# A change to a kernel

A Trainium2 kernel in raw Bass. Each change is traced through the code before it is run; then its result is given, and at the end why.

## The inputs

From the reference program:

~~~python
D_MODEL = 1024
BATCH = 1
SEQ = 512
DEPTH = 1
CHUNK = 64
N_META = 16
Q_BLOCK = 128
HEAD_DIM = 64
ROPE_DIM = HEAD_DIM // 4
ROPE_THETA = 500000.0
SB_HEADS = 8
DSA_HEADS = 8
KV_LATENT = 128
NOPE_DIM = HEAD_DIM - ROPE_DIM
IDX_HEADS = 8
IDX_DIM = 64
TOPK_MAX = 256
N_GROUPS = 4
EXP_PER_GROUP = 8
N_EXPERTS = N_GROUPS * EXP_PER_GROUP
TOP_E = 2
D_EXPERT = 512
EXPERT_BLOCK = 128
NORM_EPS = 1e-6
SB_W = SB_HEADS * HEAD_DIM
DSA_W = DSA_HEADS * HEAD_DIM
SPLITS = (SB_W, SB_W, SB_W, DSA_W, KV_LATENT, ROPE_DIM, IDX_HEADS * IDX_DIM, IDX_DIM, IDX_HEADS, D_MODEL, D_MODEL)
IN_WIDTH = 3 * SB_W + DSA_W + KV_LATENT + ROPE_DIM + IDX_HEADS * IDX_DIM + IDX_DIM + IDX_HEADS + 2 * D_MODEL
D_MIX = D_MODEL
CONV_CH = D_MIX // 2
CONV_GROUPS = 8
CONV_K = 3
N_HEADS = 8
N_KV_HEADS = 2
ATTN_WIDTH = N_HEADS * HEAD_DIM
KV_WIDTH = N_KV_HEADS * HEAD_DIM
IN_WIDTH_2 = 3 * CONV_CH + ATTN_WIDTH + 2 * KV_WIDTH
WINDOW = 128
BLOCK = 128
N_BUCKETS = 32
MAX_DISTANCE = 128
def setup_inputs(seed=0):
    out = dict(first_inputs(seed))
    for name, value in second_inputs(seed + 1).items():
        if name != "x":
            out[name + "_2"] = value
    return out
def setup_inputs(seed=0):
    import zlib
    import numpy as np
    out = dict(_drawn_inputs(seed))
    spreads = {}
    factors = {'b_group': 2.943,
     'b_router': 2.982,
     'q_norm_g_2': 4.786,
     'k_norm_g_2': 4.656,
     'sinks_2': 200.0}
    for name, (base, spread) in spreads.items():
        noise = np.random.default_rng([zlib.crc32(name.encode()), seed]).standard_normal(out[name].shape)
        drawn = base * np.exp(spread * noise) if base else spread * noise
        out[name] = jnp.asarray(drawn.astype(out[name].dtype))
    for name, factor in factors.items():
        out[name] = (out[name] * factor).astype(out[name].dtype)
    return out
~~~

## The kernel

This version passes the check below. Parts that the changes do not touch are left out, as marked.

~~~python
import numpy as np
import concourse.bass as bass
from concourse import mybir
from concourse.alu_op_type import AluOpType as ALU
from contextlib import ExitStack
from functools import partial
F32 = mybir.dt.float32
F32R = mybir.dt.float32r
U32 = mybir.dt.uint32
I32 = mybir.dt.int32
F16 = mybir.dt.float16
ACT = mybir.ActivationFunctionType
# ... lines 13 to 20 left out
        self.sem, self.by, self.n, self.at, self.total = sem, by, 0, {}, None
# ... lines 22 to 40 left out
    def then_inc(self, sem, value):
        return self
# ... lines 43 to 47 left out
    def wait_ge(self, sem, value):
        if value > self.seen.get(id(sem), 0):
            self.seen[id(sem)] = value
            if not self.counting:
                self.eng.wait_ge(sem, value)
# ... lines 53 to 88 left out
ARENA = 53200
RING = 4096
O_TEMP = 16384
# ... lines 92 to 103 left out
class Stage:
    def __init__(self, counter, name, engines):
        has = engines.split()
        self.pe = counter(name + "_pe") if "pe" in has else None
        self.ac = counter(name + "_act") if "ac" in has else None
        self.dv = counter(name + "_dve") if "dv" in has else None
        self.po = counter(name + "_pool") if "po" in has else None
# ... lines 111 to 120 left out
def build(nc, A, ctx):
    with nc.sbuf_tensor("arena", [128, ARENA], F32) as AR:
# ... lines 123 to 131 left out
    def alias(off, words):
        if (off, words) not in names:
            with ExitStack() as before:
                if off:
                    before.enter_context(nc.sbuf_tensor(f"before_{off}_{words}", [128, off], F32))
                with nc.sbuf_tensor(f"rounded_{off}_{words}", [128, words], F32R) as r:
# ... lines 138 to 141 left out
    def at(off, n):
        return AR[:, off:off + n]
    def at3(off, a, b):
        return AR[:, off:off + a * b].rearrange("p (a b) -> p a b", a=a)
    def short(off, n):
        return AR[:, off:off + n // 2].bitcast(F16)
# ... lines 148 to 171 left out
    o = O_TEMP
# ... lines 173 to 194 left out
    SQ = at3(O_TEMP + 8 * TK, 8, TK)
# ... lines 196 to 210 left out
    d_index_rows, d_query_rows = dma_counter("index_rows"), dma_counter("query_rows")
# ... lines 212 to 214 left out
        sp.dma_start(out=at(off, src.shape[1] if len(src.shape) == 2 else 4096), in_=src).then_inc(*ring[slot](*name))
    FULL, XONLY = halves(TK), [(0, T)]
    def inputs_sp(sp):
        sp.dma_start(out=MT, in_=A["metaT"]).then_inc(*d_gain())
        sp.dma_start(out=VEC, in_=A["vec"]).then_inc(*d_gain())
# ... lines 220 to 222 left out
        sp.dma_start(out=at(0, 1024), in_=A["wp1"][0][:, 0:1024]).then_inc(*d_block())
        sp.dma_start(out=CST[:, 0:C_ONE], in_=A["cst"][:, 0:C_ONE]).then_inc(*d_in())
        sp.dma_start(out=CST[:, C_NEG:C_N], in_=A["cst"][:, C_NEG:C_N]).then_inc(*d_in())
        sp.dma_start(out=at(1024, 3072), in_=A["wp1"][0][:, 1024:4096]).then_inc(*ring[0]("wp1", 0))
        fetch(sp, 1, RING, A["wp1"][1], "wp1", 1)
        sp.dma_start(out=COS, in_=A["cos"]).then_inc(*d_tab())
        sp.dma_start(out=SIN, in_=A["sin"]).then_inc(*d_tab())
        sp.dma_start(out=WUK, in_=A["wukT"]).then_inc(*d_tab())
        sp.dma_start(out=WUV, in_=A["wuv"]).then_inc(*d_tab())
# ... lines 232 to 258 left out
    def norm1_dv(dv):
# ... lines 260 to 265 left out
        for k in range(8):
            dv.wait_ge(*N1.ac["upper", k])
            dv.scalar_tensor_tensor(u_part(k, 1), XT[:, k, :], gain(k), u_part(k, 0).bitcast(F32), ALU.mult, ALU.subtract).then_inc(
                *N1.dv("lower", k))
# ... lines 270 to 307 left out
    def proj_sp(sp):
        sp.wait_ge(*P.dv["split", 3])
        fetch(sp, 0, 0, A["wp1"][2], "wp1", 2)
        sp.wait_ge(*P.dv["split", 7])
        fetch(sp, 1, RING, A["wp1"][3], "wp1", 3)
        sp.wait_ge(*P.dv["split", 11])
# ... lines 314 to 317 left out
        sp.wait_ge(*P.dv["split", 15])
# ... lines 319 to 322 left out
        sp.wait_ge(*P.dv["split", 17])
# ... lines 324 to 330 left out
        sp.dma_start(out=KID[64:128, :], in_=KIX[0:64, :]).then_inc(*d_rot())
# ... lines 332 to 340 left out
    def split_upper(ac, i):
        raw, there = proj_raw(i)
        ac.wait_ge(*there)
        if i >= 3:
            ac.wait_ge(*P.pe["chunk", i - 3])
        ac.activation(parts(WSP1[i % 3], 8)[:, 0], raw, ACT.Copy).then_inc(*P.ac("split", i))
    def split_lower(dv, i):
        raw, there = proj_raw(i)
        v = parts(WSP1[i % 3], 8)
        dv.wait_ge(*there)
        dv.wait_ge(*P.ac["split", i])
        dv.tensor_tensor(v[:, 1], raw, v[:, 0].bitcast(F32), ALU.subtract).then_inc(*P.dv("split", i))
    def proj_pe(pe):
# ... lines 354 to 358 left out
        def project(j, b, hs, base):
            pe.wait_ge(*P.dv["split", j])
            claim(*range(b, b + len(hs)))
            w = parts(WSP1[j % 3], 8)
            for i, (a, n) in enumerate(hs):
                for k in range(8):
                    pe.wait_ge(*N1.dv["lower", k])
# ... lines 366 to 496 left out
            dv.tensor_tensor(t2, PS[:, b, :], si, ALU.mult).then_inc(*P.dv(name, "read"))
# ... lines 498 to 594 left out
    U_LO = [alias(O_TEMP + 2 * TK * y, 2 * TK)[:, :].rearrange("p (k t) -> p k t", k=2)[:, :, META:TK] for y in range(4)]
# ... lines 596 to 611 left out
    def gate_lower(po, i):
        for half in range(2):
            po.wait_ge(*D.ac["upper", i, half])
            po.tensor_tensor(gate_lo(i, half), gate_raw(i, half), GATE_HI[i % 3][half].bitcast(F32), ALU.subtract).then_inc(
                *D.po("lower", i, half))
# ... lines 617 to 693 left out
        ac.activation(e, e, ACT.Exp, scale=-1.0).then_inc(*S.ac())
        ac.wait_ge(*S.ac.now())
        ac.activation(e, e, ACT.Ln, bias=1.0).then_inc(*S.ac(*name))
# ... lines 697 to 742 left out
    def stick_dv(dv):
        for h in range(8):
# ... lines 745 to 752 left out
            if h in (1, 2, 3, 4):
                y = h - 1
                dv.wait_ge(*S.ac["u", y])
                dv.tensor_tensor(U_LO[y], UT[:, 2 * y:2 * y + 2, META:TK],
                                 U_HI[y].bitcast(F32), ALU.subtract).then_inc(*S.dv("u", y))
# ... lines 758 to 766 left out
        po.affine_select(out=x, in_=x, pattern=[[1, 128]], compare_op=ALU.is_gt, fill=0.0,
                         base=0, channel_multiplier=-1).then_inc(*S.po(*name))
# ... lines 769 to 781 left out
    OLAT = at3(O_TEMP + 8 * TK, 8, T)
    YB = QI
    o_va = O_TEMP + 8 * TK + 4 * TK + 4 * T
# ... lines 785 to 805 left out
        sp.dma_start(out=XT[:, :, META:TK], in_=A["xT"].rearrange("(k p) t -> p k t", p=128)).then_inc(*d_x2())
        wait_all(sp, D)
    def sparse_pe(pe):
# ... lines 809 to 814 left out
        def gate():
# ... lines 816 to 818 left out
            for k in range(8):
                pe.wait_ge(*D.po["lower", i, k // 4])
# ... lines 821 to 826 left out
        def index(n):
            nk, np_, w = keys_of(n)
            for j in range(4):
                for i in range(np_):
                    for x in range(2):
                        p0, b = 64 * x, 2 * x + i
                        claim(b)
                        ins = pe.matmul(PS[:, b, 0:w], QI[p0:p0 + 64, j, 128 * n:128 * n + 128],
                                        (KID if x else KIX)[p0:p0 + 64, i * w:i * w + w], True, True)
                        if i == np_ - 1:
                            ins.then_inc(*D.pe("index", n, 2 * j + x))
                        bank[b] = D.ac["index", n, 2 * j + x]
# ... lines 839 to 869 left out
        index(0)
        gate()
        gate()
        for n in range(4):
            if n < 3:
                index(n + 1)
# ... lines 876 to 889 left out
    def sparse_ac(ac):
# ... lines 891 to 898 left out
        def index(n):
            nk, np_, w = keys_of(n)
            for h in range(8):
                b = 2 * (h % 2)
                if n or h > 1:
                    ac.wait_ge(*(D.dv["score", n, h - 2] if h > 1 else D.dv["score", n - 1, h + 6]))
                ac.wait_ge(*D.pe["index", n, h])
                ac.activation(RS[h % 2][:, 0:nk].rearrange("p (a b) -> p a b", a=np_), PS[:, b:b + np_, 0:w], ACT.Relu).then_inc(
                    *D.ac("index", n, h))
        gate_upper(ac, 1)
        index(0)
# ... lines 910 to 912 left out
        before = None
        for n in range(4):
            nk, _, _ = keys_of(n)
            if n < 3:
                index(n + 1)
# ... lines 918 to 945 left out
    def sparse_dv(dv):
# ... lines 947 to 949 left out
        def scores(n):
            sc = SCM[n % 2]
            for h in range(8):
                dv.wait_ge(*D.ac["index", n, h])
# ... lines 954 to 981 left out
        before = None
# ... lines 983 to 1016 left out
    def sparse_po(po):
        made = [1]
        def lower(count):
# ... lines 1020 to 1023 left out
        lower(16)
        wait_all(po, D)
    U = Stage(counter, "up", "pe ac dv")
    o = O_TEMP + 8 * TK
    ZT = [at3(o + 1024 * i, 2, T) for i in range(2)]; o += 2048
    YR = [[alias(x + 2048 * i, 2048) for i in range(2)] for x in (O_TEMP, o)]; o += 4096
# ... lines 1030 to 1032 left out
    assert o_qi + 4 * T + 4096 <= O_TEMP + 21904
# ... lines 1034 to 1045 left out
    def rows_lower(dv, x, i):
        v = parts(YR[x][i], 2)
        dv.wait_ge(*U.ac["y", x, i])
        dv.tensor_tensor(v[:, 1], Y2[x][:, 2 * i:2 * i + 2, :], v[:, 0].bitcast(F32), ALU.subtract).then_inc(*U.dv("y", x, i))
    def split_up(ac, i):
        raw, there, kk = up_raw(i)
        ac.wait_ge(*there)
# ... lines 1053 to 1055 left out
    def split_rest(dv, i):
        raw, there, kk = up_raw(i)
        v = parts(WSPU[i % 4], kk)
        dv.wait_ge(*there)
        dv.wait_ge(*U.ac["w", i])
        dv.tensor_tensor(v[:, 1], raw, v[:, 0].bitcast(F32), ALU.subtract).then_inc(*U.dv("w", i))
# ... lines 1062 to 1064 left out
        sp.dma_start(out=WGR[:, :, 0:36], in_=A["wgr"].rearrange("p (k e) -> p k e", k=8)).then_inc(*d_rt())
        sp.dma_start(out=BGR, in_=A["bgr"]).then_inc(*d_rt())
        sp.dma_start(out=SNK, in_=A["snk"]).then_inc(*d_rt())
        sp.dma_start(out=RB8[0:32, :], in_=A["relb"]).then_inc(*d_rt())
        sp.dma_start(out=HOT[0:32, :], in_=A["hot"]).then_inc(*d_rt())
        sp.dma_start(out=GFF, in_=A["gffn"]).then_inc(*d_rt())
# ... lines 1071 to 1144 left out
    def up_dv(dv):
# ... lines 1146 to 1152 left out
        for m in range(4):
# ... lines 1154 to 1167 left out
            dv.tensor_tensor(v[:, 1], ZT[m % 2], v[:, 0].bitcast(F32), ALU.subtract).then_inc(*U.dv("zr", m))
# ... lines 1169 to 1181 left out
    o = O_TEMP + 2 * RING
# ... lines 1183 to 1238 left out
    PLACES = [(5, O_TEMP + RING), (4, O_TEMP), (1, RING), (7, o_free), (0, 0), (2, 2 * RING), (3, 3 * RING), (6, o_w2x), (8, o_utok)]
# ... lines 1240 to 1245 left out
        sp.dma_start(out=at(off, 4096), in_=A[MATS[i % 3]][i // 3].rearrange(ROWS_IN[i % 3], p=128)).then_inc(
            *ring[s]("expert", i))
# ... lines 1248 to 1268 left out
    def route_pe(pe):
# ... lines 1270 to 1296 left out
        ins.then_inc(*R.pe("index"))
# ... lines 1298 to 1325 left out
    def route_dv(dv):
# ... lines 1327 to 1388 left out
        dv.tensor_tensor(XD, XP, XD, ALU.subtract).then_inc(*R.dv())
# ... lines 1390 to 1405 left out
        dv.tensor_tensor(RBASE, rows, RTM, ALU.subtract).then_inc(*R.dv())
# ... lines 1407 to 1414 left out
        dv.wait_ge(*R.pe["index"])
# ... lines 1416 to 1422 left out
        for i in range(2):
            dv.tensor_copy(XI[64 * i:64 * i + 64, :].bitcast(U32), FILL[64 * i:64 * i + 64, i:32:2]).then_inc(
                *(R.dv("index") if i else R.dv()))
# ... lines 1426 to 1428 left out
        dv.tensor_copy(YI.bitcast(U32), FILL[:, NS:2 * NS]).then_inc(*R.dv("y index"))
# ... lines 1430 to 1433 left out
        dv.tensor_tensor(GF, EV[:, :, 1], EV[:, :, 0], ALU.subtract).then_inc(*R.dv("gap"))
# ... lines 1435 to 1453 left out
        po.indirect_dma_start(out=XR[g % 2], out_offset=None, in_=xu,
                              in_offset=bass.IndirectOffsetOnAxis(ap=XI[:, g:g + 1].bitcast(U32), axis=0),
                              bounds_check=T - 1, oob_is_err=False).then_inc(*d_x[g % 2]("x", g))
    def store_y(po, s, x, inc):
        po.indirect_dma_start(out=yb, out_offset=bass.IndirectOffsetOnAxis(ap=YI[:, s:s + 1].bitcast(U32), axis=0),
                              in_=YS[x], in_offset=None, bounds_check=4 * T + 127, oob_is_err=False).then_inc(*inc)
    def route_po(po):
# ... lines 1461 to 1466 left out
        po.wait_ge(*R.dv["index"])
# ... lines 1468 to 1748 left out
        sp.dma_start(out=rs, in_=RSC).then_inc(*d_bias("rs"))
# ... lines 1750 to 1759 left out
    o = O_TEMP
# ... lines 1761 to 1770 left out
    assert o >= O_TEMP + 16384
    BI = at3(o, 8, 256); o += 2048
    RSC = AR[0:8, o:o + 384]; o += 384
# ... lines 1774 to 1842 left out
    def final_dv(dv, ahead):
        def own():
            dv.wait_ge(*FN.dv.now())
        def rest(k):
            v = parts(HNR[k // 2], 2)
            dv.wait_ge(*F.ac["hn", k])
            dv.scalar_tensor_tensor(v[:, 1, k % 2, :], HNF[:, k, :], MOD[:, k:k + 1], v[:, 0, k % 2, :].bitcast(F32),
                                    ALU.add, ALU.subtract).then_inc(*F.dv("hn", k))
# ... lines 1851 to 1891 left out
    def splits_ac(ac):
        made = [0]
        def ahead(j):
            while made[0] < min(j, 26):
                i = made[0]
                made[0] += 1
                raw, there = mix_raw(i)
                ac.wait_ge(*there)
# ... lines 1900 to 1903 left out
    def splits_dv(dv):
        made = [0]
        def ahead(j):
            while made[0] < min(j, 26):
                i = made[0]
                made[0] += 1
                raw, there = mix_raw(i)
                v = parts(WSPF[i % 4], 8)
                dv.wait_ge(*there)
                dv.wait_ge(*F.ac["w", i])
                dv.tensor_tensor(v[:, 1], raw, v[:, 0].bitcast(F32), ALU.subtract).then_inc(*F.dv("w", i))
# ... lines 1915 to 1920 left out
    def mix_pe(pe):
        final_pe(pe)
        before = [None] * 8
# ... lines 1924 to 1926 left out
        def product(j, b, ks, rows, there):
            w = parts(WSPF[j % 4], 8)
            for k in ks:
                pe.wait_ge(*there(k))
# ... lines 1931 to 2041 left out
        def there(k):
            return F.dv["conv split", k // 2] if k < 4 else F.dv["y split", 3]
        def begin(i):
# ... lines 2045 to 2047 left out
            product(18 + i, b, (0, 1), rows, there)
        before[4:6] = [F.dv["uc", 3], F.dv["yc", 3]]
        before[3] = F.dv["score", 3]
# ... lines 2051 to 2058 left out
        before[0], before[1], before[2], before[6] = F.dv["mean", 3], F.dv["normed", 3], F.dv["normed", 3], F.ac["y square", 3]
        for i in range(8):
# ... lines 2061 to 2066 left out
            for k in ks:
                pe.wait_ge(*there(k))
# ... lines 2069 to 2077 left out
    def mix_ac(ac):
# ... lines 2079 to 2123 left out
        def normed(r):
            ac.wait_ge(*F.dv["normed", r])
            for y in range(2):
                ac.activation(parts(YZ[y], 2)[:, 0, :, 128 * r:128 * r + 128], YT2[:, 2 * y:2 * y + 2, 128 * r:128 * r + 128],
                              ACT.Copy).then_inc(*F.ac("y split", r, y))
        def conv_split(i):
# ... lines 2130 to 2134 left out
            ac.activation(parts(HCR[i], 2)[:, 0], YC[:, 2 * i:2 * i + 2, :], ACT.Copy).then_inc(*F.ac("conv split", i))
# ... lines 2136 to 2172 left out
    def mix_dv(dv):
# ... lines 2174 to 2239 left out
        def split(r):
            for y in range(2):
                v = parts(YZ[y], 2)[:, :, :, 128 * r:128 * r + 128]
                dv.wait_ge(*F.ac["y split", r, y])
                dv.tensor_tensor(v[:, 1], YT2[:, 2 * y:2 * y + 2, 128 * r:128 * r + 128], v[:, 0].bitcast(F32),
                                 ALU.subtract).then_inc(*(F.dv("y split", r) if y else F.dv()))
        def conv_split(i):
            v = parts(HCR[i], 2)
            dv.wait_ge(*F.ac["conv split", i])
            dv.tensor_tensor(v[:, 1], YC[:, 2 * i:2 * i + 2, :], v[:, 0].bitcast(F32), ALU.subtract).then_inc(
                *F.dv("conv split", i))
        dv.wait_ge(*d_bias.end())
        for i in range(12):
# ... lines 2253 to 2278 left out
            if i in SCALES:
                split(SCALES[i])
# ... lines 2281 to 2288 left out
        split(2)
        means(3)
        normed(3)
        split(3)
# ... lines 2293 to 2304 left out
    KEYS = at3(O_TEMP + 1536, 16, 128)
    xs = nc.dram_tensor("xs", [128, 8, 512], F32, kind="Internal").ap()
    hs = nc.dram_tensor("hs", [128, 8, 512], F32, kind="Internal").ap()
    DT, SMALL_T = 320, 64
    gd = nc.dram_tensor("gd", [128, 32, DT, 4], F32, kind="Internal").ap()
    o = O_TEMP + 1536
# ... lines 2311 to 2315 left out
    assert o <= 2 * O_TEMP
    o = 2 * O_TEMP
# ... lines 2318 to 2363 left out
    PARTS16 = short(OW + 4640, 2 * DT).rearrange("p (s t) -> p s t", s=2)
# ... lines 2365 to 2368 left out
    FH = [alias(O_TEMP + 9216 + 1024 * k, 1024) for k in range(5)] + [alias(O_EQ + 1024 * k, 1024) for k in range(3)]
    WQH = [alias(O_TEMP, 1024), alias(O_EQ + 3072, 1024)]
    o = O_TEMP + 9216 + 5 * 1024
    FU = [o, 0, 2048, 2 * RING, 2 * RING + 2048, RING, RING + 2048, 0]
    assert o + 2048 <= 2 * O_TEMP
    FUH = [alias(x, 1024) for x in FU]
    FUL = [alias(x + 1024, 1024) for x in FU]
    FP = [at(3 * RING + DT * i, DT) for i in range(8)]
# ... lines 2377 to 2379 left out
    def query_rows(k):
        return FH[k][:, :].rearrange("p (s t) -> p s t", s=2)
# ... lines 2382 to 2399 left out
        sp.dma_start(out=KEYS, in_=A["keysT"]).then_inc(*d_keys())
# ... lines 2401 to 2403 left out
        sp.dma_start(out=xs, in_=X).then_inc(*d_xs("xs"))
        sp.dma_start(out=hs, in_=H2).then_inc(*d_xs("hs"))
# ... lines 2406 to 2413 left out
    def keys_pe(pe):
# ... lines 2415 to 2427 left out
        for c in range(16):
# ... lines 2429 to 2433 left out
            for k in range(8):
                pe.wait_ge(*Y.ac["rows", k])
                pe.matmul(PS[:, f, :], w[0][:, k, :], query_rows(k)[:, 0, :], k == 0, False)
            pe.wait_ge(*Y.po["wq", c])
            for k in range(8):
                pe.matmul(PS[:, f, :], w[1][:, k, :], query_rows(k)[:, 0, :], False, False)
            for k in range(8):
                pe.wait_ge(*K.dv["rows", k])
                ins = pe.matmul(PS[:, f, :], w[0][:, k, :], query_rows(k)[:, 1, :], False, k == 7)
# ... lines 2443 to 2446 left out
        for u in range(8):
            pe.wait_ge(*Y.po["lower", u])
# ... lines 2449 to 2453 left out
            for k in range(8):
                hv = query_rows(k)[:, :, 0:DT]
                for i, (x, y) in enumerate(THREE):
                    ins = pe.matmul(PS[:, u % 3, 0:DT], w[x][:, k, :], hv[:, y, :], k == 0 and i == 0, k == 7 and i == 2)
# ... lines 2458 to 2460 left out
    def out_first(ac, u):
        ac.wait_ge(*Y.pe["product", u])
        ac.activation(FP[u], PS[:, u % 3, 0:DT], ACT.Gelu_apprx_tanh).then_inc(*Y.ac("out", u))
    def keys_ac(ac):
# ... lines 2465 to 2480 left out
        for k in range(8):
            ac.wait_ge(*N3.dv["out", k])
            ac.activation(query_rows(k)[:, 0], H2[:, k, :], ACT.Identity, bias=MOD[:, 24 + k:25 + k]).then_inc(*Y.ac("rows", k))
# ... lines 2484 to 2526 left out
    def keys_dv(dv):
# ... lines 2528 to 2559 left out
        for k in range(8):
            dv.wait_ge(*Y.ac["rows", k])
            dv.scalar_tensor_tensor(query_rows(k)[:, 1], H2[:, k, :], MOD[:, 24 + k:25 + k], query_rows(k)[:, 0].bitcast(F32),
                                    ALU.add, ALU.subtract).then_inc(*K.dv("rows", k))
# ... lines 2564 to 2575 left out
        dv.tensor_copy(SF, SI.bitcast(U32)).then_inc(*K.dv("index"))
        wait_all(dv, K)
    def keys_po(po):
        def query_rest(c):
            po.wait_ge(*Y.ac["wq", c])
            po.tensor_tensor(query_lower(c)[:, :], query_raw(c), WQH[c % 2][:, :].bitcast(F32), ALU.subtract).then_inc(
                *Y.po("wq", c))
        def first_rest(u):
            po.wait_ge(*Y.ac["upper", u])
            po.tensor_tensor(FUL[u][:, :], at(FU[u] + 1024, 1024), FUH[u][:, :].bitcast(F32), ALU.subtract).then_inc(
                *Y.po("lower", u))
# ... lines 2587 to 2597 left out
                first_rest(FIRST_SPLIT[c])
        sums(6)
        first_rest(5)
        first_rest(6)
        first_rest(7)
        wait_all(po, K)
        po.wait_ge(*d_xs["hs"])
    G = Stage(counter, "gather", "pe ac dv po")
    d_gd = [[dma_counter(f"gd{i}{j}") for j in range(4)] for i in range(2)]
    d_small = dma_counter("small")
    SPL = [alias(x, 2048) for x in (8192, 6144, 4096, 2048, 0)]
    FB = 3 * RING
    GG_W = 2 * DT + SMALL_T
    assert FB + 8 * DT <= FB + 3072 == 15360
    rows = [O_TEMP + 2048 + 1024 * i for i in range(6)] + [15360] + [O_TEMP, O_TEMP + 1024] + [FB + 1024 * i for i in range(3)]
    o = O_TEMP + 128 * SMALL_T
    assert rows[5] + 1024 == o
    H2R = at3(o, 8, DT)
    GSL = [o + 4 * DT * i for i in range(2)]; o += 8 * DT
    RAW = [o, o + 2048, 10240]; o += 4096
    G_FIRST = [o, o + 768]
    slots = [o]; o += GG_W
    W32 = [at3(o + 64 * i, 2, 32) for i in range(4)]; o += 256
    assert max(o, G_FIRST[1] + 768) <= 2 * O_TEMP
    o = 2 * O_TEMP
    HSR = [alias(o + 4 * DT * i, 4 * DT) for i in range(4)]; o += 16 * DT
    slots += [o, o + GG_W]; o += 2 * GG_W
    ZS, WT, BOTH = at(o, 128), at(o + 128, 64), at(o + 192, 64); o += 256
    Z2 = at(o, SMALL_T); o += SMALL_T
    slots += [o]; o += GG_W
    assert o <= O_IT
    GGR = [alias(x, GG_W) for x in slots]
    o = OW
    GE = [at(o + DT * i, DT) for i in range(3)]; o += 3 * DT
    H2T = at(o, 1024); o += 1024
    H2T2 = at(o, 1024); o += 1024
    QUARTER_OF = [0, 0, 1, 1, 2, 2, 3, 3, 0, 0, 0, 0, 0, 0]
    ROWS_OF = [at(x, 1024) for x in [o, o + 1024] + rows]
    H2S = at3(FB + 8 * DT, 8, 512 - DT)
    assert FB + 8 * DT + 8 * (512 - DT) == O_TEMP
    assert o + 2048 <= 52624
    LEAD = 2
    QUADS_OF = (32, 32, 16)
# ... lines 2641 to 2647 stand in the diff
        n = max(n for n in CHOICE if CHOICE[n] <= q4)
        return n, q4 - CHOICE[n]
    def tile_of(q4):
        return min(q4 // 32, 2)
    def g_of(x):
        o = 0 if x % 2 else O_TEMP
        return AR[:, o:o + 8192].rearrange("p (a t r) -> p a t r", a=32, r=4)
    def hs_parts(y):
        return HSR[y][:, :].rearrange("p (s k t) -> p s k t", s=2, k=2)
    OCTS = QUADS // 2
# ... lines 2658 to 2664 stand in the diff
    def of_oct(o8):
        m = tile_of(2 * o8)
        t0 = 8 * o8 - 128 * m
        return m, turned16(m)[:, :, t0:t0 + 8].rearrange("p s (g t) -> p s g t", g=4)
    PARTS = ((0, 0), (0, 4), (1, 0), (1, 4))
    IPARTS = ((0, 0), (0, 8), (1, 0), (1, 8))
    def own_of(n, s, i):
        return SF[:, n].rearrange("p (h s) i -> p s i h", s=2)[:, s, i:i + 8].unsqueeze(3).to_broadcast([128, 8, 8, 16])
    def own_indices(s, h):
        v = SF3.rearrange("p (h s) k -> p h s k", s=2)
        return v[:, h:h + 4, s, :].unsqueeze(2).to_broadcast([128, 4, 16, 16])
    def gather_pe(pe):
        def codes(n, part):
            s, i0 = IPARTS[part]
            pe.wait_ge(*G.ac["identity"])
            if n and part == 0:
                pe.wait_ge(*G.dv["eq", n, 1, 8])
            pe.wait_ge(*(G.po if n else G.dv)["own", n, s, i0])
            for i in range(i0, i0 + 8):
                ins = pe.matmul(codes_of(n)[:, 128 * s:128 * s + 128], ID16, EQ[n > 0][s][:, i, :], i == 0, i == 15)
            if part == 3:
                ins.then_inc(*G.pe("codes", n))
        def turn(n):
            pe.wait_ge(*G.ac["codes", n])
            pe.wait_ge(*G.dv["split"])
            if n == 2:
                pe.wait_ge(*G.dv["number", n])
            if n:
                pe.wait_ge(*G.dv["it", n - 1])
            for s in range(4):
                ins = pe.transpose(turned16(n)[:, s, :], (IAB16 + [x[:, 128 * n:128 * n + 128] for x in WHL])[s], ID16)
            if n == 2:
                ins = pe.transpose(PS[:, 7, 384:512], NUMF, IDENT)
            ins.then_inc(*G.pe("turn", n))
        for part in range(4):
            codes(0, part)
        turn(0)
        pe.wait_ge(*Y.ac["out", 7])
        for m in range(3):
            for x4 in range(QUADS_OF[m]):
                q4 = FIRST[m] + x4
                o8, b = q4 // 2, q4 % 6
                i = o8 % NB
                pe.wait_ge(*G.dv["hot", o8])
                pe.wait_ge(*G.po["hot", o8])
                pe.wait_ge(*G.ac["hot", o8])
                if q4 > 5:
                    pe.wait_ge(*G.ac["g", q4 - 6 + 1 - q4 % 2])
                for x in range(4):
                    t = 4 * (q4 % 2) + x
                    for part in (UPW, LOW):
                        ins = pe.matmul(PS[:, b, 128 * x:128 * x + 128], EQS[i][:, 1, t // 2, :, t % 2], part[i][:, t // 2, :, t % 2], part is UPW, part is LOW)
                ins.then_inc(*G.pe("g", q4))
                n, step = chosen_in(q4)
                if step in SUM:
                    codes(n, SUM.index(step))
                if step == TURN:
                    turn(n)
    def gather_ac(ac):
        def own():
            for s, i in IPARTS:
                ac.activation(OWN[s][:, i:i + 8].rearrange("p i (h k) -> p i h k", h=8), own_of(0, s, i), ACT.Copy).then_inc(
                    *G.ac("own", 0, s, i))
        def codes(n):
            ac.wait_ge(*G.pe["codes", n])
            ac.activation(short(OW + 5024, 256), codes_of(n), ACT.Copy).then_inc(*G.ac("codes", n))
        def exps(n):
            if n == 0:
                ac.wait_ge(*G.dv["px"])
                ac.activation(PX, PX, ACT.Exp).then_inc(*G.ac("px"))
            elif n == 2:
                ac.wait_ge(*G.dv["pxs"])
                ac.activation(PXS, PXS, ACT.Exp).then_inc(*G.ac("pxs"))
        def weighted(o8):
            i = o8 % NB
            ac.wait_ge(*G.dv["first8", o8])
            low = low_by_scalar(o8)
            for x in range(2):
                ac.activation(UPW[i][:, 3, :, x], EQS[i][:, 0, 3, :, x], ACT.Copy, scale=WSC[:, 0, o8, x:x + 1]).then_inc(
                    *(G.ac("hot", o8) if x and not low else G.ac()))
            for x in range(low):
                ac.activation(LOW[i][:, 3, :, x], EQS[i][:, 0, 3, :, x], ACT.Copy, scale=WSC[:, 1, o8, x:x + 1]).then_inc(
# ... lines 2747 to 2752 stand in the diff
        for m in range(3):
            for x4 in range(QUADS_OF[m]):
                q4 = FIRST[m] + x4
                if q4 % 2 == 0 and q4 // 2 + LEAD < OCTS:
                    weighted(q4 // 2 + LEAD)
                x, y4 = q4 // 16, q4 % 16
                if x > 1 and y4 == 0:
                    for q in range(4):
                        ac.wait_ge(*d_gd[x % 2][q]["g", x - 2])
                if q4 % 2:
                    b = q4 % 6 - 1
                    both = PS[:, b:b + 2, :].rearrange("p b c -> p (b c)")
                    ac.wait_ge(*G.pe["g", q4])
                    ac.activation(g_of(x)[:, :, 4 * y4 - 4:4 * y4 + 4, :], both.rearrange("p (x a r) -> p a x r", x=8, r=4),
                                  ACT.Copy, scale=1.0 / ONE16).then_inc(*G.ac("g", q4))
                if q4 == EARLY_SPLIT:
                    split_act(ac, 0)
                n, step = chosen_in(q4)
                if step == EXPS:
                    exps(n)
# ... lines 2773 to 2782 stand in the diff
        def own():
            dv.wait_ge(*G.dv.now())
        def pairs(n, *those):
            for s, i in those:
                eq, mine = EQ[n > 0][s][:, i:i + 8, :], OWN[s][:, i:i + 8, :]
                own()
                dv.wait_ge(*G.ac["identity"])
                if n:
                    dv.tensor_tensor(eq, PH[s][:, 128 * n:128 * n + 128].unsqueeze(1).to_broadcast([128, 8, 128]), io[:, i:i + 8].unsqueeze(2).to_broadcast([128, 8, 128]),
                                     ALU.is_equal).then_inc(*G.dv("eq", n, s, i))
                else:
                    dv.tensor_tensor(eq.rearrange("p i (b a) -> p i b a", a=8),
                                     PH[s][:, 0:128].rearrange("p (b a) -> p b a", a=8).unsqueeze(1).to_broadcast([128, 8, 16, 8]),
                                     IOR[:, i:i + 8].unsqueeze(2).to_broadcast([128, 8, 16, 8]), ALU.is_equal).then_inc(*G.dv())
                    dv.wait_ge(*G.ac["own", n, s, i])
                    own()
                    dv.tensor_tensor(eq, eq, mine, ALU.mult).then_inc(*G.dv("own", n, s, i))
        def places():
            best = TV[:, 0:3].rearrange("p n h k -> p (n h) k")
            ti = TI[:, 0:3].rearrange("p n h k -> p (n h k)").bitcast(U32)
            first, second = PH
            own()
            dv.tensor_tensor(PX, best, best[:, :, 0:1].to_broadcast([128, 24, 16]), ALU.subtract).then_inc(*G.dv("px"))
            dv.tensor_scalar(EIGHTHS, ti, 3, None, ALU.logical_shift_right).then_inc(*G.dv())
            dv.tensor_scalar(QUARTERS, ti, 2, None, ALU.logical_shift_right).then_inc(*G.dv())
            dv.tensor_copy(RANK, ti).then_inc(*G.dv())
            own()
            dv.tensor_copy(first, EIGHTHS).then_inc(*G.dv())
            dv.tensor_copy(second, QUARTERS).then_inc(*G.dv())
            own()
            dv.tensor_scalar(first, first, -1.0, 0.0, ALU.add, ALU.max).then_inc(*G.dv())
            own()
            dv.scalar_tensor_tensor(first, second, -6.0, first, ALU.add, ALU.max).then_inc(*G.dv())
            own()
            dv.scalar_tensor_tensor(first, RANK, -48.0, first, ALU.add, ALU.max).then_inc(*G.dv())
            own()
            dv.tensor_scalar(second, first, 8.0, 8.0, ALU.mult, ALU.add).then_inc(*G.dv())
            dv.tensor_scalar(CAP_AT, first, 4.0, 24.0, ALU.mult, ALU.add).then_inc(*G.dv())
            own()
            dv.scalar_tensor_tensor(second, first, 16.0, second, ALU.mult, ALU.min).then_inc(*G.dv())
            dv.scalar_tensor_tensor(CAP_AT, first, 48.0, CAP_AT, ALU.add, ALU.min).then_inc(*G.dv())
            own()
            dv.tensor_tensor(second, second, CAP_AT, ALU.min).then_inc(*G.dv())
            own()
            dv.tensor_tensor(second, RANK, second, ALU.subtract).then_inc(*G.dv())
        def weights():
# ... lines 2829 to 2839 left out
            dv.scalar_tensor_tensor(WHL[1], flat, ONE16, WHL[0], ALU.mult, ALU.subtract).then_inc(*G.dv("split"))
# ... lines 2841 to 2850 left out
        def last_tile():
            own()
            dv.tensor_tensor(PXS.rearrange("p (h k) -> p h k", h=8), TV[:, 3], TV[:, 3, :, 0:1].to_broadcast([128, 8, 16]),
                             ALU.subtract).then_inc(*G.dv("pxs"))
            dv.tensor_copy(SF3, SF[:, 3]).then_inc(*G.dv())
        def number():
            dv.wait_ge(*G.ac["codes", 2])
            dv.scalar_tensor_tensor(NUMF, IAB16[0], 128.0, IAB16[1], ALU.mult, ALU.add).then_inc(*G.dv("number", 2))
            own()
            dv.tensor_copy(NUM2.bitcast(U32), NUMF).then_inc(*G.dv("idx", 2))
        def equal(o8):
            i, (m, there) = o8 % NB, of_oct(o8)
            dv.wait_ge(*G.dv["it", m])
            if o8 >= NB:
                dv.wait_ge(*G.pe["g", 2 * (o8 - NB) + 1])
            for s in range(2):
                dv.tensor_tensor(EQS[i][:, s], IO2.rearrange("p (a t) -> p a t", t=2).unsqueeze(1).to_broadcast([128, 4, 128, 2]),
                                 there[:, s].unsqueeze(2).to_broadcast([128, 4, 128, 2]), ALU.is_equal).then_inc(
                    *(G.dv("eq8", o8) if s else G.dv("first8", o8)))
        def weighted(o8):
            i, (m, there) = o8 % NB, of_oct(o8)
            dv.wait_ge(*G.dv["first8", o8])
            dv.tensor_tensor(UPW[i][:, 0:3], EQS[i][:, 0, 0:3], there[:, 2, 0:3].unsqueeze(2).to_broadcast([128, 3, 128, 2]),
                             ALU.mult).then_inc(*G.dv("hot", o8))
        dv.wait_ge(*K.ac["s", 14])
        dv.tensor_copy(io, IO[:, 0:16]).then_inc(*G.dv())
        dv.wait_ge(*G.ac["identity"])
        places()
        pairs(0, *IPARTS)
        weights()
        turned_in(0)
        equal(0)
        equal(1)
        weighted(0)
        for m in range(3):
            for x4 in range(QUADS_OF[m]):
                q4 = FIRST[m] + x4
                o8 = q4 // 2 + LEAD
                if q4 % 2 == 0 and o8 < OCTS:
                    equal(o8)
                if q4 % 2 == 0 and o8 <= OCTS:
                    weighted(o8 - 1)
                n, step = chosen_in(q4)
                if (n, step) == (2, 0):
                    last_tile()
                if step in PICK:
                    pairs(n, IPARTS[PICK.index(step)])
                if (n, step) == (2, NUMBER):
# ... lines 2899 to 2913 stand in the diff
            eq = EQ[1][s][:, i:i + 8].rearrange("p i (h k) -> p i h k", h=8)
            po.tensor_tensor(eq, eq, own_of(n, s, i), ALU.mult).then_inc(*G.po("own", n, s, i))
        def weighted(o8):
            i, w = o8 % NB, 4 - low_by_scalar(o8) // 2
            po.wait_ge(*G.dv["first8", o8])
            po.tensor_tensor(LOW[i][:, 0:w], EQS[i][:, 0, 0:w],
                             PARTS16[:, 1, 8 * o8:8 * o8 + 2 * w].rearrange("p (g t) -> p g t", t=2).unsqueeze(2).to_broadcast([128, w, 128, 2]),
                             ALU.mult).then_inc(*G.po("hot", o8))
        for o8 in range(LEAD):
            weighted(o8)
        for m in range(3):
            for x4 in range(QUADS_OF[m]):
                q4 = FIRST[m] + x4
                if q4 % 2 == 0 and q4 // 2 + LEAD < OCTS:
                    weighted(q4 // 2 + LEAD)
# ... lines 2929 to 2934 stand in the diff
    AHEAD = 3
    UNITS = dense_units()
    LOOP, TAIL = UNITS[:-3], (125, 126, 127)
    assert tuple(UNITS[-3:]) == tuple(("v", x) for x in TAIL)
    FEW, REST, ROUNDS = SMALL_T, 128, 32
    DOTS, FEW_DOTS, SUMS = {}, {}, {}
    for k in range(FEW):
        FEW_DOTS.setdefault(3 + 52 * k // FEW, []).append(k)
    for k in range(REST):
        DOTS.setdefault(57 + 88 * k // REST, []).append(k)
        SUMS.setdefault(148 + 92 * k // REST, []).append(k)
    WEIGHTS = {56: "few", 146: "rest"}
    ROUND = {63 + 175 * r // 31: r for r in range(ROUNDS)}
    FOLD = {240: "few", 244: "rest"}
    ROWS_IN_TURN = []
    for j in range(len(UNITS)):
        ROWS_IN_TURN += [("few dot", k, 0) for k in FEW_DOTS.get(j, [])]
        ROWS_IN_TURN += [("dot", k, 0) for k in DOTS.get(j, [])]
        ROWS_IN_TURN += [("sum", k, 0) for k in SUMS.get(j, [])]
        if j in ROUND:
            ROWS_IN_TURN += [("round", ROUND[j], c) for c in range(2)]
    ROW_NO = {x: i for i, x in enumerate(ROWS_IN_TURN)}
    def unit(kind, x):
        return UNITS.index((kind, x))
    def rows_of(*x):
        i = ROW_NO[x]
        return ROWS_OF[i % len(ROWS_OF)], d_rows[i % len(ROWS_OF)]["row", i]
    def raw_piece(sp, c):
        sp.dma_start(out=at(RAW[c % 3], 2048), in_=A["uv"][c]).then_inc(*ring[c % 3]("raw", c))
    def g_piece(sp, p):
        sp.dma_start(out=at(GSL[p % 2], 4 * DT), in_=gd[:, p].rearrange("p t r -> p (t r)")).then_inc(*ring[3 + p % 2]("g", p))
    def g_slice(x):
        return at(GSL[(x // 4) % 2], 4 * DT).rearrange("p (t r) -> p t r", r=4)[:, :, x % 4]
    TURNED_ROWS = [at(O_TEMP + 2048 + 1024 * i, 1024) for i in range(3)]
    def dense_sp(sp):
        def write(x, q):
# ... lines 2971 to 2976 stand in the diff
        sp.dma_start(out=H2S, in_=hs[:, :, DT:512]).then_inc(*d_hrest("rest"))
        for x in range(3):
            sp.wait_ge(*G.ac["g", 16 * x + 15])
            for q in range(4):
                write(x, q)
        sp.wait_ge(*G.dv["px2"])
        sp.wait_ge(*G.dv["idx", 2])
        for c in range(2):
            sp.dma_start(out=PXS2[64 * c:64 * c + 64, :], in_=PX2[64:128, 64 * c:64 * c + 64]).then_inc(*d_small())
            sp.dma_start(out=IDX2[64 * c:64 * c + 64, :], in_=NUM2[64:128, 64 * c:64 * c + 64]).then_inc(*d_small())
        sp.wait_ge(*d_gd[1][0]["g", 1])
        sp.wait_ge(*d_gd[0][0]["g", 2])
        for p in range(2):
            sp.dma_start(out=at3(G_FIRST[p], 192, 4), in_=gd[:, p, 0:192, :]).then_inc(*ring[3 + p]("g", p))
        sp.wait_ge(*G.ac["g", 63])
        for q in (3, 2, 1, 0):
            write(3, q)
        wait_all(sp, G)
        write(4, 0)
        def piece(c):
            sp.wait_ge(*E.dv["split", 2 * (c - 3) + 1])
            if c >= 8 and c % 4 == 0 and c < 124 - 3:
                p = c // 4 + 1
                kind, x = UNITS[2 * c - 4]
                assert (kind, x) == ("u", 4 * p)
                if p > 3:
                    sp.wait_ge(*E.dv["weighted", 4 * p - 5])
                sp.wait_ge(*d_gd[0][p // 8]["g", 4])
                g_piece(sp, p)
            raw_piece(sp, c)
        sp.wait_ge(*d_gd[1][0]["g", 3])
        sp.wait_ge(*d_gd[0][0]["g", 4])
        g_piece(sp, 2)
        piece(3)
        write(4, 1)
        piece(4)
        write(4, 2)
        piece(5)
        write(4, 3)
        for c in range(6, len(UNITS) // 2):
            if c == 40:
                sp.wait_ge(*E.dv["idx", 3])
                sp.dma_start(out=X, in_=xs).then_inc(*d_xl("x"))
# ... lines 3020 to 3023 left out
        sp.dma_start(out=out[:, :, DT:T], in_=X[:, :, DT:T]).then_inc(*d_out())
        for n in (0, 2, 1):
            t0, t1 = 128 * n, min(128 * n + 128, DT)
# ... lines 3027 to 3030 left out
    def gated(x):
        return at(FB + DT * x, DT) if x < 8 else GE[x % 3]
    def gg_of(x):
        return GGR[x % 4][:, 0:2 * DT].rearrange("p (s t) -> p s t", s=2)
# ... lines 3035 to 3063 left out
    def dense_pe(pe):
# ... lines 3065 to 3082 left out
                if name == "few":
                    for p in (0, 64):
                        ins = pe.matmul(PS[p:p + 64, 6 + k // 4, c:c + 128], H2S[:, k, 0:FEW], IDENT, True, True)
                else:
                    ins = pe.transpose(PS[:, 6 + k // 4, c:c + 128], H2S[:, k, FEW:FEW + 128], IDENT)
            ins.then_inc(*E.pe("few rows" if name == "few" else "rows"))
        def few_weights():
            pe.wait_ge(*E.dv["w", "few"])
            for c in range(2):
                p = 64 * c
                ins = pe.matmul(PS[p:p + 64, 6, 0:64], Z2[p:p + 64, :], IDENT[p:p + 64, p:p + 64], True, True)
            ins.then_inc(*E.pe("wt"))
        def fold_few():
            pe.wait_ge(*E.ac["few sum"])
            for k in range(4):
                ins = pe.transpose(PS[:, 6, 128 * k:128 * k + 128], H2T2[:, 128 * k:128 * k + 128], IDENT)
            ins.then_inc(*E.pe("fold", "few"))
        def fold_rest():
            pe.wait_ge(*E.dv["sum", REST - 1])
            pe.wait_ge(*E.dv["fold", "few", 7])
            pe.wait_ge(*E.ac["gelu", 127])
            for k in range(8):
                ins = pe.transpose(PS[:, 6 + k // 4, 128 * (k % 4):128 * (k % 4) + 128], H2T[:, 128 * k:128 * k + 128], IDENT)
            ins.then_inc(*E.pe("fold", "rest"))
        def sums_of(j, x, n):
            gg, v = gg_of(x), SPL[j % 5][:, :].rearrange("p (s d) -> p s d", s=2)
            if n < 2:
                for i, (y, z) in enumerate(THREE):
                    for half in range(2):
                        ins = pe.matmul(PS[:, 2 * n + half, :], gg[:, z, 128 * n:128 * n + 128], v[:, y, 512 * half:512 * half + 512],
                                        x == 0 and i == 0, x == 127 and i == 2)
                return ins
            for half in range(2):
                ins = pe.matmul(PS[:, 4 + half, :], GGR[x % 4][:, 576:704], v[:, 0, 512 * half:512 * half + 512], x == 0, False)
            for half in range(2):
                ins = pe.matmul(PS[0:64, 4 + half, :], gg[:, 0, 256:DT], v[:, 1, 512 * half:512 * half + 512], False, x == 127)
            return ins
        def turn(n):
            pe.wait_ge(*E.ac["turned", n])
            pe.wait_ge(*E.dv["turned", n])
            for k in range(8):
                rows = TURNED_ROWS[n][:, 128 * k:128 * k + 128]
                if n < 2:
                    ins = pe.transpose(PS[:, 2 * n + k // 4, 128 * (k % 4):128 * (k % 4) + 128], rows, IDENT)
# ... lines 3127 to 3134 stand in the diff
            if j == 1:
                pe.wait_ge(*G.ac["g", QUADS - 1])
            if j == 2:
                rows_of_hidden("few")
            elif j == 4:
                rows_of_hidden("rest")
            if x > 8 and kind == "u":
                pe.wait_ge(*(E.ac["gelu", x - 1] if x > 9 else E.ac["rows"]))
            if kind == "u":
                w = SPL[j % 5][:, :].rearrange("p (s k b) -> p s k b", s=2, k=8)
                for k in range(8):
                    hv = hs_parts(k // 2)[:, :, k % 2, :]
                    for i, (y, z) in enumerate(THREE):
                        ins = pe.matmul(PS[:, 7, 0:DT], w[:, y, k, :], hv[:, z, :], k == 0 and i == 0, k == 7 and i == 2)
            else:
                pe.wait_ge(*E.dv["gg", x])
                sums_of(j, x, 1)
                ins = sums_of(j, x, 2)
                ins = sums_of(j, x, 0)
            ins.then_inc(*E.pe("done", j))
            if WEIGHTS.get(j - 2) == "few":
                few_weights()
            if j in ROUND:
                gather_round(ROUND[j])
            if j in FOLD:
                (fold_rest if FOLD[j] == "rest" else fold_few)()
        for n in (0, 2, 1):
            for x in TAIL:
                pe.wait_ge(*E.dv["split", unit("v", x)])
                pe.wait_ge(*E.dv["gg", x])
                ins = sums_of(unit("v", x), x, n)
            ins.then_inc(*E.pe("tile", n))
            if n == 2:
                turn(0)
        turn(2)
        turn(1)
    def split_act(ac, j):
        if j >= 5:
            ac.wait_ge(*E.pe["done", j - 5])
        elif j:
            ac.wait_ge(*d_gd[1][4 - j]["g", 3])
        if j == 4:
            ac.wait_ge(*E.dv["weighted", 7])
        ac.wait_ge(*ring[(j // 2) % 3]["raw", j // 2])
        ac.activation(SPL[j % 5][:, 0:1024], at(RAW[(j // 2) % 3] + 1024 * (j % 2), 1024), ACT.Copy).then_inc(*E.ac("split", j))
    def dense_ac(ac):
        def split(j):
            split_act(ac, j)
        def upper(x, e):
# ... lines 3184 to 3187 left out
            ac.activation(GGR[x % 4][:, 2 * DT:GG_W], e[:, 256:DT], ACT.Copy).then_inc(*E.ac("gg", x))
        split(1)
        split(2)
        for x in range(4):
            upper(x, gated(x))
        for j, (kind, x) in enumerate(UNITS):
            if j + AHEAD < len(UNITS):
                split(j + AHEAD)
# ... lines 3196 to 3201 left out
            if kind == "u":
# ... lines 3203 to 3206 left out
                ac.activation(e, PS[:, 7, 0:DT], ACT.Gelu_apprx_tanh).then_inc(*E.ac("gelu", x))
# ... lines 3208 to 3221 left out
    def dense_dv(dv):
        def split(j):
            s = SPL[j % 5]
            dv.wait_ge(*E.ac["split", j])
            if j == 4:
                dv.wait_ge(*E.dv["weighted", 7])
            dv.tensor_tensor(s[:, 1024:2048], at(RAW[(j // 2) % 3] + 1024 * (j % 2), 1024), s[:, 0:1024].bitcast(F32),
                             ALU.subtract).then_inc(*E.dv("split", j))
# ... lines 3230 to 3234 left out
        def product(x):
            e, p = at(FB + DT * x, DT), x // 4
# ... lines 3237 to 3241 left out
        def product_end(x):
            e, p = at(FB + DT * x, DT), x // 4
            dv.tensor_tensor(e[:, 256:DT], e[:, 256:DT], g_of(4)[:, p, :, x % 4], ALU.mult).then_inc(*E.dv("weighted", x))
        def lower(x, e):
            gg = gg_of(x)
            dv.wait_ge(*E.ac["gg", x])
            dv.tensor_tensor(gg[:, 1, :], e, gg[:, 0, :].bitcast(F32), ALU.subtract).then_inc(*E.dv("gg", x))
        def choice():
# ... lines 3250 to 3281 left out
            dv.tensor_tensor(PI[1], PI[2], PI[1], ALU.subtract).then_inc(*E.dv())
# ... lines 3283 to 3311 left out
        split(1)
        lower(0, gated(0))
        product_end(2)
        product_end(3)
        lower(1, gated(1))
        split(2)
        for x in range(4, 8):
            if x < 6:
                lower(x - 2, gated(x - 2))
# ... lines 3321 to 3323 left out
        for j, (kind, x) in enumerate(UNITS):
            if j + AHEAD < len(UNITS):
                split(j + AHEAD)
# ... lines 3327 to 3330 left out
            elif kind == "v" and x < 124:
                if x == 4:
                    weigh(8)
                lower(x + 4, gated(x + 4))
            for k in FEW_DOTS.get(j, []):
                row, there = rows_of("few dot", k, 0)
                dv.wait_ge(*E.ac["few rows"])
                dv.wait_ge(*there)
                dv.tensor_tensor_reduce(row, row, H2T2, 1.0, 0.0, ALU.mult, ALU.add, Z2[:, k:k + 1]).then_inc(*E.dv("few dot", k))
            for k in DOTS.get(j, []):
                row, there = rows_of("dot", k, 0)
                dv.wait_ge(*E.ac["rows"])
                dv.wait_ge(*there)
                dv.tensor_tensor_reduce(row, row, H2T, 1.0, 0.0, ALU.mult, ALU.add, ZS[:, k:k + 1]).then_inc(*E.dv("dot", k))
            for k in SUMS.get(j, []):
                row, there = rows_of("sum", k, 0)
                dv.wait_ge(*there)
# ... lines 3348 to 3372 left out
            if j in FOLD:
# ... lines 3374 to 3376 left out
                for k in range(8):
                    c = 128 * (k % 4)
                    src = PS[:, 6, c + 64 * (k // 4):c + 64 * (k // 4) + 64] if few else PS[:, 6 + k // 4, c:c + 128]
                    dst = X[:, k, DT:DT + FEW] if few else X[:, k, DT + FEW:T]
# ... lines 3381 to 3385 left out
        def folded(n):
            dv.wait_ge(*E.pe["turned", n])
            for k in range(8):
                if n == 2:
                    src, dst = PS[:, 4, 64 * k:64 * k + 64], X[:, k, 256:DT]
# ... lines 3391 to 3528 left out
~~~

## The check

Each version is built for the chip and then run in the instruction-level simulator with its race detector on. The run must end, and the outputs must be finite and agree with the reference within bounds. A version can fail by a data race, a semaphore race, a deadlock, NaN or inf, wrong values, a read of memory that it has not written, or a refusal by the build. The simulator fills memory that was never written with NaN and refuses most reads of bytes that still belong to an earlier tile.

## Change 1, to the kernel above

~~~diff
--- before.py
+++ after.py
@@ -2641,7 +2641,7 @@
     FIRST = (0, 32, 64, 80)
     QUADS = 80
     CHOICE = {1: 0, 2: 32}
-    EARLY_SPLIT, H_AT = 14, (22, 26, 50, 55)
+    EARLY_SPLIT, H_AT = 14, {50: 2, 55: 3}
     EXPS, PICK, SUM, CODES, TURN = 0, (9, 10, 11, 12), (13, 14, 15, 16), 17, 20
     NUMBER, THERE = 19, 22
     def chosen_in(q4):
@@ -2658,7 +2658,7 @@
     def codes_of(n):
         return PS[:, 6, 128:384] if n == 1 else PS[:, 7, 0:256]
     def low_by_scalar(o8):
-        return 2 if o8 % 2 else 0
+        return 2 if o8 % 4 else 0
     def turned16(n):
         there = PS[:, 6, 256:512] if n == 1 else PS[:, 7, 0:256]
         return there.bitcast(F16).rearrange("p (s t) -> p s t", s=4)
@@ -2747,6 +2747,9 @@
                     *(G.ac("hot", o8) if x else G.ac()))
         own()
         exps(0)
+        for k in range(4):
+            ac.activation(hs_parts(k // 2)[:, :, k % 2, :], query_rows(k)[:, :, 0:DT].bitcast(F32), ACT.Copy).then_inc(
+                *(G.ac("h", k // 2) if k % 2 else G.ac()))
         codes(0)
         for o8 in range(LEAD):
             weighted(o8)
@@ -2773,10 +2776,9 @@
                 if step == CODES:
                     codes(n)
                 if q4 in H_AT:
-                    y = H_AT.index(q4)
+                    y = H_AT[q4]
                     ac.wait_ge(*d_hl["h"])
-                    if y > 1:
-                        ac.wait_ge(*G.pe["codes", 2])
+                    ac.wait_ge(*G.pe["codes", 2])
                     ac.activation(hs_parts(y)[:, 0], H2R[:, 2 * y:2 * y + 2, :], ACT.Copy).then_inc(*G.ac("h", y))
     def gather_dv(dv):
         io = PS[:, 6, 0:16]
@@ -2899,15 +2901,6 @@
                     number()
                 if step == THERE:
                     turned_in(n)
-                if q4 - 4 in H_AT:
-                    y = H_AT.index(q4 - 4)
-                    hv = hs_parts(y)
-                    dv.wait_ge(*G.ac["h", y])
-                    dv.tensor_tensor(hv[:, 1], H2R[:, 2 * y:2 * y + 2, :], hv[:, 0].bitcast(F32), ALU.subtract).then_inc(*G.dv("h", y))
-                if q4 == EARLY_SPLIT + 4:
-                    dv.wait_ge(*E.ac["split", 0])
-                    dv.tensor_tensor(SPL[0][:, 1024:2048], at(RAW[0], 1024), SPL[0][:, 0:1024].bitcast(F32), ALU.subtract).then_inc(
-                        *G.dv("lower"))
     def gather_po(po):
         def pick(n, s, i):
             po.wait_ge(*G.dv["eq", n, s, i])
@@ -2929,6 +2922,15 @@
                 n, step = chosen_in(q4)
                 if step in PICK:
                     pick(n, *IPARTS[PICK.index(step)])
+                if q4 - 1 in H_AT:
+                    y = H_AT[q4 - 1]
+                    hv = hs_parts(y)
+                    po.wait_ge(*G.ac["h", y])
+                    po.tensor_tensor(hv[:, 1], H2R[:, 2 * y:2 * y + 2, :], hv[:, 0].bitcast(F32), ALU.subtract).then_inc(*G.po("h", y))
+                if q4 == EARLY_SPLIT + 2:
+                    po.wait_ge(*E.ac["split", 0])
+                    po.tensor_tensor(SPL[0][:, 1024:2048], at(RAW[0], 1024), SPL[0][:, 0:1024].bitcast(F32), ALU.subtract).then_inc(
+                        *G.po("split"))
     E = Stage(counter, "dense", "pe ac dv")
     d_out = dma_counter("out")
     d_rows = [dma_counter(f"rows{i}") for i in range(len(ROWS_OF))]
@@ -2971,6 +2973,7 @@
             a0 = 2 if x > 2 and q == 0 else 8 * q
             sp.dma_start(out=gd[:, a0:8 * q + 8, 64 * x:64 * x + 64, :], in_=g_of(x)[:, a0:8 * q + 8]).then_inc(*d_gd[x % 2][q]("g", x))
         sp.wait_ge(*Y.pe["product", 7])
+        sp.wait_ge(*G.ac["h", 1])
         sp.dma_start(out=H2R, in_=hs[:, :, 0:DT]).then_inc(*d_hl("h"))
         for c in range(3):
             raw_piece(sp, c)
@@ -3127,8 +3130,8 @@
                 else:
                     ins = pe.matmul(PS[:, 4, 64 * k:64 * k + 64], rows, BOTH, True, True)
             ins.then_inc(*E.pe("turned", n))
-        pe.wait_ge(*G.dv["h", 3])
-        pe.wait_ge(*G.dv["lower"])
+        pe.wait_ge(*G.po["h", 3])
+        pe.wait_ge(*G.po["split"])
         for j, (kind, x) in enumerate(LOOP):
             if j:
                 pe.wait_ge(*E.dv["split", j])
~~~

### Trace

1. The hunks, in order.
 - H_AT becomes `{50: 2, 55: 3}`; the entries 22 and 26 go.
 - `low_by_scalar` becomes `2 if o8 % 4 else 0`. It touches LOW[i] row 3, WSC, and the "hot" counters of ac and po.
 - `gather_ac` gains four copies from `query_rows(0..3)` to HSR[0] and HSR[1], emitting G.ac "h" 0 and 1.
 - The ac H_AT block always waits on codes 2.
 - dv loses the lower halves of HSR and SPL[0]. Pool gains them for y 2, 3 and SPL[0], as G.po "h" and "split".
 - sp waits on G.ac "h" 1 before loading H2R and the three raw pieces.
 - pe waits on G.po "h" 3 and "split" instead of the G.dv names.

2. Addresses. O_TEMP is 16384. `rows[5] + 1024 == o` puts H2R at 24576..27136. RAW[0] is 27136..29184, RAW[1] 29184..31232, RAW[2] 10240..12288. HSR[0] is 32768..34048, HSR[1] ends at 35328, HSR[2] and HSR[3] end at 37888. FH[0..3] is 25600..29696.

3. Values of the new copies. Is `query_rows` the same quantity as H2R? `query_rows(k)[:, 0]` carries `bias=MOD[:, 24 + k:25 + k]`, while `hs` is stored from H2. The first eight products use `hv = query_rows(k)[:, :, 0:DT]` and feed FP[0..7] through Gelu. The loop products from x = 8 use `hs_parts` in the same sum, with the same Gelu. Both therefore stand for the same hidden rows. The line that makes H2 agree is left out, but the two uses fix the equality.

4. Shapes of the copies. Source is [128, 2, 320]. Destination `hs_parts(k // 2)[:, :, k % 2, :]` is [128, 2, 320]. k = 0, 1 fill HSR[0] and k = 2, 3 fill HSR[1], upper and lower both. Both source parts are already F32R values, so copying into F32R keeps them. An F32 view as ScalarE input with an F32R output already occurs in this kernel.

5. Are the source bytes complete when ac reads? pe waits `Y.ac["rows", k]` and `K.dv["rows", k]` before reading them. `out_first` waits `Y.pe["product", u]` on ac, and pe needs `Y.ac["out", 7]` before its first gather product. The call sites in `keys_ac` are left out; with `out_first` for u = 7 there, product 7 orders ac behind both writers.

6. Can the source be overwritten first? H2R overlaps FH[0] and FH[1]; RAW[0] overlaps FH[1..3]; RAW[1] overlaps FH[3]. `sp.wait_ge(*G.ac["h", 1])` stands before all of those DMAs, and "h" 1 is the k = 3 copy, the last of the four. As for other writers, the earlier version let DMAs fill 24576..31232 after product 7, with no wait on the gather stage, so a gather buffer such as EQ[0] or OWN placed there would already have collided with them. The source side closes.

7. Destination bytes. HSR[0..1] used to be written at q4 = 22 and 26, after ac had waited on codes 0 and codes 1. Now the write comes before `codes(0)`. Could EQ[0], OWN, PX or another early temporary lie in 32768..35328? Their placement is in left-out lines. PH and WHL are read until choice 2, after q4 = 22, so they are not there. EQ[1] is used for choice 2 and only y = 2, 3 waited on codes 2, so it is not below 35328. FH[5..7] at O_EQ could be there, but product 7 is their last printed read and step 5 orders it. EQ[0] and OWN stay undetermined: an overlap would be a race, and no printed line shows one.

8. Deadlock through the new sp wait. ac reaches "h" 1 after `exps(0)`, which waits on dv "px". dv reaches "px" from `K.ac["s", 14]` and "identity", neither fed by the sp DMAs behind the new wait. Raw 0 is then loaded, and ac takes it at q4 = 14. No cycle.

9. Pool at q4 = 16: `weighted(10)`, then the wait on E.ac "split" 0, which ac issues at q4 = 14 after g 13. g 13 needs hot 6, long since issued by Pool. At q4 = 51 Pool waits on "h" 2. ac issues it at 50 after g 49 and codes 2, whose last part pe issues at q4 = 48 from Pool's picks at 41..44. At 56 Pool waits on "h" 3, issued at 55 after g 55, needing hot 27. Pool emitted hot 27 at q4 = 50. No cycle.

10. Operands on Pool. The inputs H2R, RAW[0], HSR and SPL[0] are all SBUF; the Trainium skill's PSUM page forbids Pool only PSUM. F32R output from Pool is already used by `gate_lower`. H2R reaches Pool through ac's `d_hl` wait before "h" y.

11. RAW[0] reuse. `piece(3)` waits on `E.dv["split", 1]`, which formerly also implied dv's own read for split 0; that read is now Pool's. Is it still ordered? `wait_all(sp, G)` comes before `piece(3)`, and G has a "po" counter. That also covers Pool's reads of H2R before `g_piece(3)` writes GSL[1] there.

12. pe's reads of the parts. `G.po["h", 3]` follows ac "h" 3, which follows "h" 0 and 1 on the same ac counter; pe also waits on ac g 79 before j = 1. The j = 0 product reads HSR after the po waits, and SPL[0] lower after "split". dv later rewrites SPL[0] for j = 5 through E.ac split 5, behind pe done 0. No printed reader of G.dv "h" or "lower" remains.

13. `low_by_scalar`: o8 = 0 gives 0 and w = 4; o8 = 1 gives 2 and w = 3; o8 = 2 now gives 2 and w = 3; o8 = 38 the same. Row 3 of LOW is filled by ac for x = 0, 1, and "hot" moves to the last of them. For low = 0 it stays on the UPW write. Each octet keeps one "hot" name per engine. Reuse of LOW[i] is held by "first8", after dv has waited on pe g.

14. New reads of `WSC[:, 1, o8, x:x + 1]` occur at o8 = 2, 6, ..., 38. WSC's writer is left out. It is indexed by o8 itself, and plane 0 is read for every octet, so a fill of both planes for all octets fits; a fill of odd ones only would leave the new reads without their values. Nothing printed shows that.

15. Weighing. Waits, counts, reuse and values close where lines are printed. The riskiest access is the early write to HSR[0..1], where a race is possible but unshown; next is WSC plane 1 at even octets. The overwrite of the copied rows, the most exposed new ordering, is closed by `sp.wait_ge(*G.ac["h", 1])`. The forecast is a pass.

Verdict before the run: it passes the check (chance of passing: 77 in 100).

### Result

The version passed the check. It also gave the right result on a Trainium2 chip.

## Why change 1 passed

A near version read memory that it had not written, or went out of bounds:

~~~text
RuntimeError: Attempt to read data for sbuf tensor arena (id: 6) accessed memory that's potentially conflicting with
  - rounded_25600_1024 (line 137, 
~~~

From that version to this one:

~~~diff
--- before.py
+++ after.py
@@ -2748,8 +2748,7 @@
         own()
         exps(0)
-        for y in range(2):
-            for s in range(2):
-                there = AR[:, O_TEMP + 9216 + 2048 * y:O_TEMP + 9216 + 2048 * y + 2048].rearrange("p (k s t) -> p k s t", k=2, s=2)
-                ac.activation(hs_parts(y)[:, s], there[:, :, s, 0:DT], ACT.Copy).then_inc(*(G.ac("h", y) if s else G.ac()))
+        for k in range(4):
+            ac.activation(hs_parts(k // 2)[:, :, k % 2, :], query_rows(k)[:, :, 0:DT].bitcast(F32), ACT.Copy).then_inc(
+                *(G.ac("h", k // 2) if k % 2 else G.ac()))
         codes(0)
         for o8 in range(LEAD):
~~~

The easiest place to break was the source of the four new copies. They read words 25600 to 29696, which are FH[0] to FH[3], declared as `alias(O_TEMP + 9216 + 1024 * k, 1024)`. Those bytes were last written through names such as rounded_25600_1024. The line that keeps the read right is `query_rows(k)[:, :, 0:DT].bitcast(F32)`, which goes through FH[k] itself and only views the type as F32.

The near version read the same words through `AR[:, O_TEMP + 9216 + 2048 * y:...]`. Its message names the tensor read, arena, and the conflicting owner, rounded_25600_1024, whose start is 16384 + 9216. The rule comes from the message: most reads through one tensor of bytes that still belong to another, an activation's input here among them, are refused. Values and addresses were alike in both forms, so the near fault is likely one of ownership in the checker; the near version on a chip is not run.

The second exposed point is later reuse. H2R (24576 to 27136), RAW[0] (27136 to 29184) and RAW[1] (29184 to 31232) cover those words. `sp.wait_ge(*G.ac["h", 1])` stands before these loads, and "h" 1 is raised by the k = 3 copy, so no load lands before the reads end.

The trace in hindsight. The forecast was right. Step 6 decided most of it: the new sp wait protects the copied rows. The trace is incomplete, though: steps 3 to 6 settle value, shape, writer and overwrite, but none asks whether the bytes are read under the name that wrote them, which is what the near version got wrong. Step 15 ranked the early write to HSR[0] and HSR[1] highest instead. Steps 5, 7 and 14 rested partly on left-out lines: the calls in `keys_ac`, the places of EQ[0] and OWN, and the writer of WSC. The pass settles for the simulator that these doubts bring no race and no unwritten read; the chip's right result is a separate run.

To carry over. When a change adds a read of bytes that an alias tensor wrote, check that the read goes through that same alias, and that every later load over those bytes waits for the new read.
